# A change to a kernel

A Trainium2 kernel in raw Bass. Each change is traced through the code before it is run; then its result is given, and at the end why.

## The inputs

From the reference program:

~~~python
D_MODEL = 2048
BATCH = 1
SEQ = 256
DEPTH = 1
GRID_W = 64
CTX_LEN = 256
N_MIXERS = 3
N_MOD = 6
EPS = 1e-6
NEG_INF = -1e30
D_FF = 5632
FFN_CONV = 3
CHUNK = 128
A_WIDTH = 2 * D_MODEL
A_GROUPS = 16
NA_HEADS = 16
NA_HEAD_DIM = D_MODEL // NA_HEADS
NA_KH_MAX = 8
NA_KW = 16
RNN_WIDTH = D_MODEL
RNN_HEADS = 16
RNN_HEAD_DIM = RNN_WIDTH // RNN_HEADS
RNN_CONV = 4
RG_C = 8.0
N_A_LAYERS = (DEPTH + N_MIXERS - 1) // N_MIXERS
N_B_LAYERS = (DEPTH + N_MIXERS - 2) // N_MIXERS
N_C_LAYERS = (DEPTH + N_MIXERS - 3) // N_MIXERS
DEPTH_2 = 2
CHUNK_2 = 64
N_META = 16
ROPE_THETA = 500000.0
NORM_EPS = 1e-5
N_A_LAYERS_2 = DEPTH_2 // 2
N_B_LAYERS_2 = DEPTH_2 - N_A_LAYERS_2
A_HEADS = 8
A_HEAD_DIM = D_MODEL // (2 * A_HEADS)
A_ROT = A_HEAD_DIM // 4
A_QBLOCK = 128
B_HEAD_DIM = 64
B_Q_HEADS = D_MODEL // B_HEAD_DIM
B_KV_HEADS = 4
B_GROUP = B_Q_HEADS // B_KV_HEADS
B_ROT = B_HEAD_DIM // 4
WINDOW = 128
WINDOW_CHUNKS = WINDOW // CHUNK_2
_drawn_inputs = setup_inputs
def setup_inputs(seed=0):
    out = dict(first_inputs(seed))
    for name, value in second_inputs(seed + 1).items():
        if name != "x":
            out[name + "_2"] = value
    return out
def setup_inputs(seed=0):
    import zlib
    import numpy as np
    out = dict(_drawn_inputs(seed))
    spreads = {}
    factors = {'ffn_conv_b': 3.44,
     'a_norm_2': 3.418,
     'a_lambda_q2_2': 3.05,
     'a_subln_2': 6.989,
     'kv_norm_2': 8.0,
     'b_norm_2': 8.0,
     'b_sinks_2': 8.0,
     'final_norm_2': 2.751}
    for name, (base, spread) in spreads.items():
        noise = np.random.default_rng([zlib.crc32(name.encode()), seed]).standard_normal(out[name].shape)
        drawn = base * np.exp(spread * noise) if base else spread * noise
        out[name] = jnp.asarray(drawn.astype(out[name].dtype))
    for name, factor in factors.items():
        out[name] = (out[name] * factor).astype(out[name].dtype)
    return out
~~~

## The kernel

This version passes the check below. Parts that the changes do not touch are left out, as marked.

~~~python
from contextlib import ExitStack
import concourse.bass as bass
from concourse import mybir
F32 = mybir.dt.float32
F32R = mybir.dt.float32r
ALU = mybir.AluOpType
ACT = mybir.ActivationFunctionType
AX = mybir.AxisListType
P = 128
D = 2048
T = 256
NM = 16
L = T + NM
KT = D // P
# ... lines 15 to 22 left out
BLK = ((0, 128), (128, 16), (144, 128))
# ... lines 24 to 28 left out
G_FFN = []
# ... lines 30 to 33 left out
G_A = _g
G_GATE = G_A + 12
G_AOUT = G_GATE + 4
G_KV = G_AOUT + 4
# ... lines 38 to 43 left out
QUAD_AT = tuple(12 + 3 * n for n in range(16))
Q_TURN_AT = (10, 20, 26, 35)
O_TURN_AT = (44, 50, 59, 66)
TURN_BANK = (2, 3, 4)
def quads(t, step):
    return [n for n, a in enumerate(QUAD_AT) if a + step == t]
def due(t, step, items=True, before=True):
# ... lines 51 to 57 left out
KB = 1024
BASE = 16512
O_RAW, O_HI, O_LO = BASE, BASE + 32 * KB, BASE + 48 * KB
O_XT = BASE + 64 * KB
O_V = BASE + 98 * KB
O_W = BASE + 130 * KB
O_ACC = BASE + 164 * KB
O_H = BASE + 180 * KB
O_ADA = BASE + 196 * KB
# ... lines 67 to 75 stand in the diff
    def __call__(self, ins):
        self.n += 1
        ins.then_inc(self.sem, 1)
        self.eng.wait_ge(self.sem, self.base + self.n)
def units_before(G):
    return 8 * G - 64
def program(nc, a, out):
    with ExitStack() as ctx:
        sems = {}
        def sem(name):
            if name not in sems:
                sems[name] = ctx.enter_context(nc.semaphore(name))
            return sems[name]
        def place(name, shape, off, dt=F32):
            return nc.alloc_sbuf_tensor_at(name, shape, dt, offset=off)
        raw = place("raw", [P, 4, 2, 2, 512], O_RAW)
        rawv = place("rawv", [P, 4, D], O_RAW)
        whi = place("whi", [P, 4, 2, 512], O_HI, F32R)
        wlo = place("wlo", [P, 4, 2, 512], O_LO, F32R)
        xth = place("xth", [P, KT, T], O_XT, F32R)
        xtl = place("xtl", [P, KT, T], O_XT + 17408, F32R)
        xmh = place("xmh", [P, KT, L], O_XT, F32R)
        xml = place("xml", [P, KT, L], O_XT + 17408, F32R)
# ... lines 99 to 107 left out
        acc = place("acc", [P, 2, D], O_ACC)
# ... lines 109 to 119 left out
        ntmp = place("ntmp", [P, 2, L], O_V + 16 * KB)
        dg = place("dg", [P, 3, P], O_V + 21 * KB)
        junk = place("junk", [P, D], O_V + 24 * KB)
        bcast = place("bcast", [P, D], O_W + 24 * KB)
        hm = place("hm", [P, D], O_ACC)
# ... lines 125 to 136 left out
        on = place("on", [P, 256], O_V + 26176)
# ... lines 138 to 146 left out
        bxh = place("bxh", [P, KT, T], O_W, F32R)
        bxl = place("bxl", [P, KT, T], O_W + 17408, F32R)
# ... lines 149 to 151 left out
        kk = place("kk", [P, 4, L], O_V)
        kt1 = place("kt1", [P, 2, L], O_V + 4352)
        kt2 = place("kt2", [P, 2, L], O_V + 6528)
        tabB = place("tabB", [P, 2, L], O_V + 8704)
        rotB = place("rotB", [P, P], O_V + 10880)
        kd = place("kd", [P, 4, L], O_ACC)
        vb = place("vb", [P, 3, 256], O_ACC + 4352)
        maskB = place("maskB", [P, 2, L], O_ACC + 10 * KB)
        sinkb = place("sinkb", [P, 32], O_ACC + 9600)
        tabq = place("tabq", [P, 2, 2, 16], O_ACC + 9728)
# ... lines 162 to 170 left out
        ident = place("ident", [P, P], O_S)
        ones = place("ones", [P, P], O_S + 512)
        cols = place("cols", [P, 114], O_S + 1024)
        mcol = place("mcol", [P, 4, KT], O_S + 1536)
        acol = place("acol", [P, KT], O_S + 1792)
        ccol = place("ccol", [P, KT], O_S + 1856)
        st = place("st", [P, 160], O_S + 1920)
# ... lines 178 to 183 stand in the diff
        ld = [sem(f"slab{i}_loaded") for i in range(4)]
        ada_used = sem("ada01_used")
        hi_ready, lo_ready, unit_used = sem("hi_ready"), sem("lo_ready"), sem("unit_used")
# ... lines 187 to 193 left out
        ada_w, ada_b = a["ada_w"][0], a["ada_b"]
# ... lines 195 to 197 left out
        def _(sp):
            def slab(G, q, w, k, col):
                if isinstance(G, int) and G == G_IN:
                    sp.wait_ge(ada_used, 4 * (G - 1) + q + 1)
                else:
                    sp.wait_ge(lo_ready, units_before(G) - 8 + 2 * q + 2)
                dst = raw[:, q].rearrange("p u k n -> p (u k) n")
                sp.dma_start(dst, tiles(w)[k][:, :, bass.ds(col, 512)]).then_inc(ld[q], 16)
# ... lines 206 to 212 stand in the diff
                        for q in range(4):
                            if loop:
                                sp.wait_ge(ada_used, 16 * j + 4 * i + q - 3)
                            src = ada_w[bass.ds(i * 512 + q * 128, 128), j * D:(j + 1) * D]
                            sp.dma_start(rawv[:, q], src).then_inc(ld[q], 16)
                    if loop:
                        with sp.Fori(i0, 4) as i:
# ... lines 220 to 225 stand in the diff
            with sp.Fori(0, 8) as c:
# ... lines 227 to 259 left out
        def _(pool):
# ... lines 261 to 267 left out
            def acc_start(j, slot, n):
                pool.memset(acc[:, slot], 0.0).then_inc(sem("acc_zeroed"), 1)
                pool.wait_ge(sem("acc_zeroed"), n + 1)
                if n:
                    pool.wait_ge(sem("acc_started"), 16 * n)
                pool.dma_start(acc[0:1, slot], ada_b[:, j * D:(j + 1) * D]).then_inc(sem("acc_started"), 16)
# ... lines 274 to 286 left out
            def rsqrt(name, cin, cout, w, scale, eps, parts=P):
                x, y = st[0:parts, cin:cin + w], st[0:parts, cout:cout + w]
# ... lines 289 to 313 stand in the diff
                rsqrt(name, cin, cin + 4, n, 1.0 / D, eps)
            for i in range(ITEMS):
                pool.wait_ge(sem("oss"), i + 1)
                x, y = st[:, 100:101], st[:, 101:102]
                pool.tensor_scalar(x, x, 1.0 / 256, EPS2, ALU.mult, ALU.add).then_inc(sem("ors1"), 1)
# ... lines 319 to 322 left out
            pool.wait_ge(sem("kk_ready"), 1)
# ... lines 324 to 326 left out
                                   kk[64 * e:64 * e + 64, 0:2, :]).then_inc(sem("kd_ready"), 16)
# ... lines 328 to 330 left out
        def _(act):
            def load(dst, src, name):
                act.dma_start(dst, src).then_inc(sem(name), 16)
            def cast(G, r, first=False):
                if r % 2 == 0:
                    act.wait_ge(ld[r // 2], G * 16 + 16)
                if not first:
                    act.wait_ge(unit_used, units_before(G) + (r - 3))
                act.activation(whi[:, r % 4], raw[:, r // 2, r % 2], ACT.Copy).then_inc(hi_ready, 1)
            def sums(name, srcs, cin):
                for b, src in enumerate(srcs):
                    w = src.shape[0]
                    if b:
# ... lines 344 to 364 stand in the diff
                    act.activation(v[:, bass.ds(c, 1), tok, :], ps[:, 2 * par + tok:2 * par + tok + 1, :],
                                   ACT.Gelu_apprx_tanh).then_inc(sem("v_ready"), 1)
                    act.wait_ge(sem("v_ready"), c * 2 + (tok + 1))
                    act.activation(utmp[:, None, :], v[:, bass.ds(c, 1), tok, :], ACT.Square,
# ... lines 369 to 374 stand in the diff
            def ws_load(c):
# ... lines 376 to 440 left out
            act.wait_ge(unit_used, units_before(G_OUT + 8))
# ... lines 442 to 450 stand in the diff
                                   scale=cw[:, 1, bass.ds(blk + n, 1)]).then_inc(sem(fsem), 1)
            def value_out(F):
                act.wait_ge(unit_used, units_of(F) + 16)
# ... lines 454 to 457 left out
            for p, ((f0, nf), (gu, gd)) in enumerate(zip(FPARTS, G_FFN)):
                ubase = units_before(gu) - 16 * f0
                units_of = lambda F, ub=ubase: F * 16 + ub
                def pair(f, first=False):
                    F = f + f0
                    for t in range(16):
# ... lines 464 to 467 left out
                        if t == 11:
                            act.wait_ge(unit_used, units_of(F) + 8)
                            act.wait_ge(sem("hs_done"), F)
                            taps(yg, 0, F * 4, "yg_ready")
# ... lines 472 to 478 stand in the diff
                for t in range(8 * nf):
# ... lines 480 to 483 left out
                    if p == 0 and t == 10:
                        act.wait_ge(sem("m5_spread"), 4)
                        for n in range(4):
                            act.activation(acc[:, 0, n * 512:n * 512 + 512], ps[:, 4 + n, :], ACT.Copy)\
# ... lines 488 to 493 stand in the diff
# ... lines 494 to 497 left out
            for i, name in enumerate(("a_lambda_q1_2", "a_lambda_k1_2", "a_lambda_q2_2", "a_lambda_k2_2")):
# ... lines 499 to 505 stand in the diff
# ... lines 506 to 545 left out
            def heads(j, items=True, before=True):
                for t in range(24):
                    if items:
                        group_act(j, t, before)
                    if t == 11:
                        banks_out(3 * j, G_A + (3 * j + 1), ACT.Copy, qs, "bank_read")
# ... lines 552 to 558 stand in the diff
# ... lines 559 to 577 left out
            with act.Fori(1, 4) as j:
                for r in range(8):
                    if r == 3:
# ... lines 581 to 602 stand in the diff
                    act.wait_ge(sem("b_max"), n + 1)
                    act.activation(st[:, 136:140], st[:, 132:136], ACT.Exp).then_inc(sem("b_sexp"), 1)
# ... lines 605 to 614 left out
            def pair_out(n, func, dst, done):
                for tok in range(2):
                    if tok == 0:
                        act.wait_ge(sem("pair_done"), n + 1)
                    else:
                        act.wait_ge(unit_used, units_before(G_B + n + 1))
# ... lines 621 to 629 stand in the diff
# ... lines 630 to 652 left out
        def _(dve):
            def lo(G, r):
                dve.wait_ge(hi_ready, units_before(G) + (r + 1))
                dve.tensor_tensor(wlo[:, r % 4], raw[:, r // 2, r % 2], whi[:, r % 4].bitcast(F32),
                                  ALU.subtract).then_inc(lo_ready, 1)
            def ada_add(k, kt, half, slot):
# ... lines 659 to 662 left out
                dve.scalar_tensor_tensor(out=y, in0=ada[:, half], scalar=ccol[:, bass.ds(kt, 1)], in1=y,
                                         op0=ALU.mult, op1=ALU.add).then_inc(ada_step, 1)
            def diagonals(name, col, blocks):
                dve.wait_ge(sem("rs"), RS_AT[name])
# ... lines 667 to 723 stand in the diff
# ... lines 724 to 735 left out
            def us_lo(c):
                dve.wait_ge(sem("ush_ready"), c * 2 + 2)
                for tok in range(2):
                    dve.tensor_tensor(usl[:, bass.ds(c * 4, 4), tok * P:tok * P + P],
# ... lines 740 to 746 stand in the diff
                        dve.wait_ge(sem("ssv"), 16)
                        dve.tensor_reduce(st[:, 8:10], st[:, 64:80].rearrange("p (c t) -> p t c", t=2), AX.X,
                                          ALU.add).then_inc(sem("ssv_ready"), 1)
# ... lines 750 to 771 left out
            for n in range(4):
                for t in range(16):
# ... lines 774 to 780 left out
                    if n and t == 3:
                        dve.wait_ge(unit_used, units_before(G_OUT) + 16 * n)
                        dve.wait_ge(sem("x_loaded"), 32)
                        if n == 1:
                            dve.wait_ge(sem("m2b_ready"), 4)
                        residual(n - 1, (n - 1) % 2, acc[:, 0], "resid", 0)
# ... lines 787 to 799 stand in the diff
            dve.wait_ge(sem("mred"), 4)
            own(dve.tensor_copy(mcol[:, 3], ps[:, 1, 0:KT]))
# ... lines 802 to 809 stand in the diff
                    dve.scalar_tensor_tensor(out=y[:, n, 1:T], in0=ps[:, bank + n, 0:T - 1],
                                             scalar=cw[:, 0, bass.ds(blk + n, 1)], in1=y[:, n, 1:T],
                                             op0=ALU.mult, op1=ALU.add).then_inc(sem("tap_" + ysem), 1)
# ... lines 813 to 827 left out
            for p, ((f0, nf), (gu, gd)) in enumerate(zip(FPARTS, G_FFN)):
                def pair(f, first=False):
                    F = f + f0
                    for t in range(16):
# ... lines 832 to 836 left out
                        if t == 6 and not first:
# ... lines 838 to 844 stand in the diff
                with dve.Fori(1, nf) as f:
                    pair(f)
                for t in range(8 * nf):
# ... lines 848 to 852 left out
                    if n and r == 3:
                        dve.wait_ge(unit_used, units_before(gd) + 2 * nf * n)
                        if p == 0 and n == 1:
                            dve.wait_ge(sem("m5b_ready"), 4)
                        residual(n - 1, (n - 1) % 2, acc[:, 0], "resid_f", 8 * p)
# ... lines 858 to 863 stand in the diff
                dve.scalar_tensor_tensor(out=h[:, b, :], in0=h[:, b, :], scalar=st[:, 28 + b:29 + b], in1=bcast[:, :],
# ... lines 865 to 870 left out
            for i in range(2):
                own(dve.tensor_tensor(lamv[0:1, 4, :], lamv[0:1, 2 * i, :], lamv[0:1, 2 * i + 1, :], ALU.mult))
# ... lines 873 to 885 stand in the diff
# ... lines 886 to 928 left out
            def heads(j, items=True, before=True):
                for t in range(24):
# ... lines 931 to 939 stand in the diff
# ... lines 940 to 971 left out
            with dve.Fori(1, 4) as j:
                for r in range(8):
                    if r == 6:
                        y_add(j - 1)
# ... lines 976 to 996 stand in the diff
# ... lines 997 to 1036 left out
                                             op0=ALU.add, op1=ALU.mult).then_inc(sem("pair_read"), 1)
                dve.wait_ge(sem("pair_read"), j * 2 + 10)
                dve.tensor_tensor(gb2[:, :, :], gb2[:, :, :], ob[:, j, :, :], ALU.mult).then_inc(sem("gb_prod"), 1)
            def ob_lo(j):
                dve.wait_ge(sem("obh_ready"), j + 1)
                for tok in range(2):
                    ins = dve.scalar_tensor_tensor(
                        out=obl[:, 4 * j:4 * j + 4, tok * P:tok * P + P],
                        in0=ps[:, 5 + tok, :].rearrange("p (k q) -> p k q", q=P), scalar=0.5,
# ... lines 1046 to 1051 stand in the diff
                if n >= 0 and n < 4 and t % 8 in (4, 5):
                    tok = t % 8 - 4
                    dve.wait_ge(sem("pair_read"), n * 2 + tok + 1)
# ... lines 1055 to 1076 left out
        def _(pe):
# ... lines 1078 to 1081 left out
                        pe.wait_ge(sem("pair_read"), chunk * 2 + tok - 1)
# ... lines 1083 to 1088 left out
                        mm.then_inc(sem("pair_done"), 1)
                mm.then_inc(unit_used, 1)
            def chan_unit(G, r, xh, xl, n_tok, bank, first, last, chunk=None, counted=False):
                pe.wait_ge(lo_ready, units_before(G) + (r + 1))
                for c in range(4):
# ... lines 1094 to 1099 left out
                                           start=first and i == 0 and n == 0, stop=last and i == 1 and n == 2)
# ... lines 1101 to 1115 stand in the diff
                                   start=True, stop=True)
                mm.then_inc(sem("mred"), 1)
            def row_all(slot, done):
                for n in range(4):
# ... lines 1120 to 1139 stand in the diff
            with pe.Fori(1, 4) as i:
# ... lines 1141 to 1204 left out
            for i in range(4):
                mm = pe.transpose(ps[:, 0, 88 * i:88 * i + 88], crow[:, i, :], ident[0:88, 0:88])
# ... lines 1207 to 1213 stand in the diff
                    F = f + f0
# ... lines 1215 to 1219 left out
                    else:
# ... lines 1221 to 1227 stand in the diff
                    elif first and p == 1:
# ... lines 1229 to 1237 left out
                for t in range(8 * nf):
# ... lines 1239 to 1248 left out
                        pe.wait_ge(sem("htl_ready"), f0 + r // 2 + 1)
# ... lines 1250 to 1261 stand in the diff
                    pe.wait_ge(sem("a_w"), it + 1)
# ... lines 1263 to 1303 left out
            def swap_halves(j, q):
# ... lines 1305 to 1310 stand in the diff
                mm.then_inc(sem("rot"), 1)
# ... lines 1312 to 1317 stand in the diff
                    chan_unit(*at(G_A + j * 3, t), xmh, xml, L, 0, t % 8 == 0, t % 8 == 7, chunk, True)
# ... lines 1319 to 1348 left out
            with pe.Fori(2, 4) as j:
# ... lines 1350 to 1363 stand in the diff
            for b, (c0, w) in enumerate(BLK):
                bank, col = ((6, 0), (6, 256), (7, 0))[b]
# ... lines 1366 to 1373 stand in the diff
# ... lines 1374 to 1401 left out
            def turn(src, done):
                for tok in range(2):
                    for i in range(4):
# ... lines 1405 to 1410 stand in the diff
                    turn(qx, "q_turned")
# ... lines 1412 to 1450 left out
    tabq = np.zeros((P, 2, 2, 2 * half))
    for i, b in enumerate(XB):
        c0 = BLK[b][0]
# ... lines 1454 to 1470 left out
~~~

## The check

Each version is built for the chip and then run in the instruction-level simulator with its race detector on. The run must end, and the outputs must be finite and agree with the reference within bounds. A version can fail by a data race, a semaphore race, a deadlock, NaN or inf, wrong values, a read of memory that it has not written, or a refusal by the build. The simulator fills memory that was never written with NaN and refuses most reads of bytes that still belong to an earlier tile.

## Change 1, to the kernel above

~~~diff
--- before.py
+++ after.py
@@ -67,9 +67,12 @@
 O_S = BASE + 204 * KB
 def at(G, t):
     return G + t // 8, t % 8
-TILES0 = {"n1": 0, "n2": 16, "a": 32, "b": 48, "b2": 64}
+TILES0 = {"n1": 0, "n2": 16, "a": 32, "b": 48}
 RS_AT = {"n1": 1, "v": 2, "n2": 3, "f": 4, "a": 5, "b": 6, "z": 7}
 DG_AT = {"n1": 1, "n2": 2, "a": 3, "b": 4}
+def tiles_at(t, lead):
+    t -= lead
+    return range(4) if t == 0 else range(2 * t + 2, 2 * t + 4) if 0 < t < 7 else ()
 class Own:
     def __init__(self, eng, sem, base=0):
         self.eng, self.sem, self.base, self.n = eng, sem, base, 0
@@ -178,6 +181,8 @@
         neghalf = place("neghalf", [P, 8], O_S + 2560)
         rows = place("rows", [96, 6, P], O_V)
         crow = place("crow", [88, 4, P], O_V)
+        crows = place("crows", [16, P], O_V + 3 * KB)
+        brow = place("brow", [1, 2, D], O_W)
         ps = ctx.enter_context(nc.psum_tensor("ps", [P, 8, 512], F32))
         C_C, C_G0, C_G1, C_AN, C_KVN, C_BN = (slice(16 * i, 16 * i + 16) for i in range(6))
         C_BS, C_SUB = 96, 112
@@ -206,7 +211,7 @@
             def chunk(G, w, k0, col):
                 for q in range(4):
                     slab(G, q, w, k0 + q, col)
-            sp.dma_start(h[:, :, :], a["x"][0].rearrange("(b p) n -> p b n", p=P)).then_inc(sem("x_loaded"), 16)
+            sp.dma_start(crows[:, :], a["c"][0].rearrange("(r q) -> r q", q=P)).then_inc(sem("c_loaded"), 16)
             for j in range(2):
                 for i0, loop in (((0, False), (1, True)) if j == 0 else ((0, True),)):
                     def four(i):
@@ -220,6 +225,7 @@
                             four(i)
                     else:
                         four(i0)
+                        sp.dma_start(h[:, :, :], a["x"][0].rearrange("(b p) n -> p b n", p=P)).then_inc(sem("x_loaded"), 16)
             chunk(G_IN, w_in, 0, GW)
             with sp.Fori(1, 8) as c:
                 chunk(G_IN + c, w_in, 0, c * 512 + GW)
@@ -289,25 +295,23 @@
                 pool.tensor_scalar(x, x, scale, eps, ALU.mult, ALU.add).then_inc(sem("rs1"), 1)
                 pool.wait_ge(sem("rs1"), RS_AT[name])
                 pool.tensor_tensor(y, x, neghalf[0:parts, 0:w], ALU.pow).then_inc(sem("rs"), 1)
-            acc_start(0, 0, 0)
-            acc_start(1, 1, 1)
             pool.wait_ge(sem("ss_n1"), 2)
             rsqrt("n1", 0, 4, 2, 1.0 / D, EPS1)
             pool.wait_ge(sem("mred"), 1)
-            acc_start(2, 0, 2)
+            acc_start(2, 0, 0)
             stream_ada(2, 0)
             pool.wait_ge(sem("mred"), 2)
-            acc_start(3, 1, 3)
+            acc_start(3, 1, 1)
             stream_ada(3, 16, 0, 2)
             pool.wait_ge(sem("ssv_ready"), 1)
             rsqrt("v", 8, 12, 2, 1.0 / GW, EPS1)
             stream_ada(3, 16, 2)
             pool.wait_ge(sem("mred"), 3)
-            acc_start(4, 1, 4)
+            acc_start(4, 1, 2)
             stream_ada(4, 32)
             pool.wait_ge(sem("ss_n2"), 2)
             rsqrt("n2", 16, 20, 2, 1.0 / D, EPS1)
-            acc_start(5, 0, 5)
+            acc_start(5, 0, 3)
             stream_ada(5, 48)
             for name, cin, n, eps in (("f", 24, 2, EPS1), ("a", 32, 3, EPS2)):
                 pool.wait_ge(sem("ss_" + name), n)
@@ -344,21 +348,23 @@
                         act.wait_ge(sem("ss_" + name), b)
                     act.activation(junk[0:w, :], src, ACT.Square,
                                    accum_out=st[0:w, cin + b:cin + b + 1]).then_inc(sem("ss_" + name), 1)
-            def spread(name, n, xh):
-                for k in range(KT):
-                    act.wait_ge(sem("ntmp"), TILES0[name] + k + 1)
-                    act.activation(xh[:, k, 0:n], ntmp[:, k % 2, 0:n], ACT.Copy).then_inc(sem("nh"), 1)
+            def spread(name, t, dests, lead=4):
+                for k in tiles_at(t, lead):
+                    for e, (n, xh) in enumerate(dests):
+                        i = k * len(dests) + e
+                        act.wait_ge(sem("ntmp"), TILES0[name] + i + 1)
+                        act.activation(xh[:, k, 0:n], ntmp[:, i % 2, 0:n], ACT.Copy).then_inc(sem("nh"), 1)
+            act.wait_ge(sem("c_turned"), 1)
+            act.activation(ccol[:, :], ps[:, 2, 0:KT], ACT.Silu).then_inc(sem("ccol_ready"), 1)
+            load(brow[:, :, :], ada_b[:, 0:2 * D].rearrange("o (j n) -> o j n", n=D), "bias_loaded")
             vecs = (a["c"][0], a["norm_g"][0, 0], a["norm_g"][0, 1], a["a_norm_2"][0], a["kv_norm_2"], a["b_norm_2"][0])
             for i, src in enumerate(vecs):
                 load(rows[16 * i:16 * i + 16, 0, :], src.rearrange("(r q) -> r q", q=P), "rows_loaded")
             load(rows[0:16, 1, :], a["a_b_s"][0], "rows_loaded")
             load(rows[16:18, 1, :], a["a_subln_2"][0].rearrange("(r q) -> r q", q=P), "rows_loaded")
-            act.wait_ge(sem("cols_ready"), 1)
-            act.activation(ccol[:, :], cols[:, C_C], ACT.Silu).then_inc(sem("ccol_ready"), 1)
             act.wait_ge(sem("x_loaded"), 16)
             act.wait_ge(sem("const_ready"), 3)
             sums("n1", [h[:, 0, :], h[:, 1, :]], 0)
-            spread("n1", T, xth)
             def v_out(c, par):
                 act.wait_ge(unit_used, c * 8 + 8)
                 for tok in range(2):
@@ -369,6 +375,8 @@
                                    accum_out=st[:, bass.ds(c * 2 + (64 + tok), 1)]).then_inc(sem("ssv"), 1)
             def v_chunk(c, par, first=False):
                 for r in range(8):
+                    if isinstance(c, int):
+                        spread("n1", c * 8 + r, [(T, xth)], 0)
                     if r == 3 and not first:
                         v_out(c - 1, 1 - par)
                     cast(G_IN + c, r, first and r < 4)
@@ -442,9 +450,10 @@
             for i in range(3):
                 load(crow[:, i, :], a["ffn_conv_w"][0, i].rearrange("(r q) -> r q", q=P), "crow_loaded")
             load(crow[:, 3, :], a["ffn_conv_b"][0].rearrange("(r q) -> r q", q=P), "crow_loaded")
+            for t in range(4):
+                cast(G_FFN[0][0], t)
             act.wait_ge(sem("resid"), 8)
             sums("n2", [h[:, 0, :], h[:, 1, :]], 16)
-            spread("n2", T, xth)
             def taps(y, bank, blk, fsem):
                 for n in range(4):
                     act.activation(y[:, n], ps[:, bank + n, 0:T], ACT.Identity, bias=cw[:, 3, bass.ds(blk + n, 1)],
@@ -472,7 +481,10 @@
                         if t == 13:
                             act.wait_ge(sem("yg_done"), F + 1)
                             act.activation(sg[:, :, :], yg[:, :, :], ACT.Silu).then_inc(sem("sg_ready"), 1)
-                        cast(*at(gu + f * 2, t))
+                        if first and p == 0:
+                            spread("n2", t, [(T, xth)])
+                        if not (first and p == 0 and t < 4):
+                            cast(*at(gu + f * 2, t))
                 pair(0, True)
                 with act.Fori(1, nf) as f:
                     pair(f)
@@ -488,6 +500,8 @@
                                .then_inc(sem("m5b_ready"), 1)
                     cast(*at(gd, t))
             load(bcast[:, :], a["final_g"].rearrange("(o n) -> o n", o=1).broadcast_to([P, D]), "bcast_loaded")
+            for t in range(4):
+                cast(G_A, t)
             act.wait_ge(sem("resid_f"), 24)
             sums("f", [h[:, 0, :], h[:, 1, :]], 24)
             load(hm[0:NM, :], a["meta_tokens_2"], "meta_loaded")
@@ -499,7 +513,6 @@
                 load(lamv[0:1, i, :], a[name], "lamv_loaded")
             load(tabA[:, :, :], a["tab_a"], "tabA_loaded")
             load(rotA[:, :], a["rot_a"], "tabA_loaded")
-            spread("a", L, xmh)
             act.wait_ge(sem("lam_sum"), 1)
             act.activation(st[0:1, 116:118], st[0:1, 114:116], ACT.Exp).then_inc(sem("lam_exp"), 1)
             def banks_out(n, G, func, dst, done):
@@ -552,7 +565,10 @@
                     if t == 19:
                         banks_out(3 * j + 1, G_A + (3 * j + 2), ACT.Copy, ks, "bank_read")
                     item_act(t, j, items, before)
-                    cast(*at(G_A + j * 3, t))
+                    if not items:
+                        spread("a", t, [(L, xmh)])
+                    if items or t > 3:
+                        cast(*at(G_A + j * 3, t))
             heads(0, False, False)
             heads(1, True, False)
             with act.Fori(2, 4) as j:
@@ -581,22 +597,15 @@
                         y_out(j - 1)
                     cast(G_AOUT + j, r)
             y_out(3)
+            for r in range(4):
+                cast(G_KV, r)
             act.wait_ge(sem("y_added"), 12)
             load(tabB[:, :, :], a["tab_b"], "tabB_loaded")
             load(rotB[:, :], a["rot_b"], "tabB_loaded")
             sums("b", [h[:, 0, :], hm[0:NM, :], h[:, 1, :]], 48)
-            spread("b", L, xmh)
-            spread("b2", T, bxh)
-            for r in range(8):
+            for r in range(4, 8):
+                spread("b", r, [(L, xmh), (T, bxh)])
                 cast(G_KV, r)
-            act.wait_ge(unit_used, units_before(G_KV + 1))
-            load(tabq[:, :, :, :], a["tab_q"], "tabq_loaded")
-            load(sinkb[:, :], a["b_sinks_2"].broadcast_to([P, 32]), "tabq_loaded")
-            act.activation(kk[:, :, :], ps[:, 0:4, 0:L], ACT.Copy).then_inc(sem("kk_raw"), 1)
-            act.wait_ge(sem("vb_turned"), 1)
-            for b, (c0, w) in enumerate(BLK):
-                cp = act.activation(vb[0:w, b, :], ps[0:w, (6, 6, 7)[b], (0, 256, 0)[b]:(0, 256, 0)[b] + 256], ACT.Copy)
-            cp.then_inc(sem("vb_ready"), 1)
             def quad_act(t):
                 for n in quads(t, 4):
                     nk = (144, L)[n // 2 % 2]
@@ -621,9 +630,22 @@
                     act.activation(dst[:, tok, :], ps[:, tok, :], func, scale=0.5 if func == ACT.Tanh else 1.0)\
                        .then_inc(sem(done), 1)
             for t in range(72):
+                spread("b", t + 8, [(L, xmh), (T, bxh)])
+                if t == 3:
+                    act.wait_ge(unit_used, units_before(G_KV + 1))
+                    act.activation(kk[:, :, :], ps[:, 0:4, 0:L], ACT.Copy).then_inc(sem("kk_raw"), 1)
+                    load(tabq[:, :, :, :], a["tab_q"], "tabq_loaded")
+                    load(sinkb[:, :], a["b_sinks_2"].broadcast_to([P, 32]), "tabq_loaded")
+                if t == 4:
+                    act.wait_ge(sem("vb_turned"), 1)
+                    for b, (c0, w) in enumerate(BLK):
+                        bank, col = ((6, 0), (6, 256), (7, 0))[b]
+                        cp = act.activation(vb[0:w, b, :], ps[0:w, bank, col:col + 256], ACT.Copy)
+                    cp.then_inc(sem("vb_ready"), 1)
                 if t % 8 == 3 and t > 8:
                     n = t // 8 - 1
                     if n < 4:
+                        act.wait_ge(sem("kd_ready"), 64)
                         pair_out(n, ACT.Copy, qx, "pair_read")
                     else:
                         pair_out(n, ACT.Tanh, gb1, "gb_ready")
@@ -667,57 +689,75 @@
                 for i, w in enumerate(blocks):
                     d = dve.tensor_scalar(dg[0:w, i, 0:w], ident[0:w, 0:w], st[0:w, col + i:col + i + 1], None, ALU.mult)
                 d.then_inc(sem("dg"), 1)
-            def spread(name, n, xh, xl, gain, shift):
-                def low(k):
-                    dve.wait_ge(sem("nh"), TILES0[name] + k + 1)
-                    dve.tensor_tensor(xl[:, k, 0:n], ntmp[:, k % 2, 0:n], xh[:, k, 0:n].bitcast(F32),
+            def spread(name, t, dests, lead=4):
+                m = len(dests)
+                def low(i):
+                    n, xh, xl = dests[i % m][0:3]
+                    k = i // m
+                    dve.wait_ge(sem("nh"), TILES0[name] + i + 1)
+                    dve.tensor_tensor(xl[:, k, 0:n], ntmp[:, i % 2, 0:n], xh[:, k, 0:n].bitcast(F32),
                                       ALU.subtract).then_inc(sem("nl"), 1)
-                for k in range(KT):
-                    dve.wait_ge(sem("nt"), TILES0[name] + k + 1)
-                    if k > 1:
-                        dve.wait_ge(sem("nl"), TILES0[name] + k - 1)
-                    src = ps[:, 4 + k % 4, 0:n]
-                    if shift is None:
-                        ins = dve.tensor_scalar(ntmp[:, k % 2, 0:n], src, gain[:, k:k + 1], None, ALU.mult)
-                    else:
-                        ins = dve.tensor_scalar(ntmp[:, k % 2, 0:n], src, gain[:, k:k + 1], shift[:, k:k + 1],
-                                                ALU.mult, ALU.add)
-                    ins.then_inc(sem("ntmp"), 1)
-                    if k:
-                        low(k - 1)
-                low(KT - 1)
+                for k in tiles_at(t, lead):
+                    for e, (n, xh, xl, gain, shift) in enumerate(dests):
+                        i = k * m + e
+                        dve.wait_ge(sem("nt"), TILES0[name] + k + 1)
+                        if i > 1:
+                            dve.wait_ge(sem("nl"), TILES0[name] + i - 1)
+                        src, dst = ps[:, 4 + k % 4, 0:n], ntmp[:, i % 2, 0:n]
+                        if e:
+                            src = ps[:, 4 + k % 4, 0:2 * (P + NM)].rearrange("p (b q) -> p b q", q=P + NM)[:, :, 0:P]
+                            dst = dst.rearrange("p (b q) -> p b q", q=P)
+                        if shift is None:
+                            ins = dve.tensor_scalar(dst, src, gain[:, k:k + 1], None, ALU.mult)
+                        else:
+                            ins = dve.tensor_scalar(dst, src, gain[:, k:k + 1], shift[:, k:k + 1], ALU.mult, ALU.add)
+                        ins.then_inc(sem("ntmp"), 1)
+                        if i:
+                            low(i - 1)
+                if KT - 1 in tiles_at(t, lead):
+                    low(KT * m - 1)
             own = Own(dve, sem("dve_own"))
-            dve.wait_ge(sem("cols_turned"), 1)
-            dve.tensor_copy(cols[:, :], ps[:, 0, 0:114]).then_inc(sem("cols_ready"), 1)
             dve.wait_ge(sem("ccol_ready"), 1)
             for j in range(2):
-                dve.wait_ge(sem("acc_started"), 16 * (j + 1))
                 def four(i, j):
                     for q in range(4):
                         dve.wait_ge(ld[q], i * 16 + (64 * j + 16))
                         if not isinstance(i, int) or i + j + q:
                             dve.wait_ge(ada_used, i * 4 + (16 * j + q))
-                        dve.scalar_tensor_tensor(out=acc[:, j], in0=rawv[:, q], scalar=ccol[:, bass.ds(i * 4 + q, 1)],
-                                                 in1=acc[:, j], op0=ALU.mult, op1=ALU.add).then_inc(ada_used, 1)
+                        if isinstance(i, int) and q == 0:
+                            dve.tensor_scalar(acc[:, j], rawv[:, q], ccol[:, 0:1], None, ALU.mult).then_inc(ada_used, 1)
+                        else:
+                            dve.scalar_tensor_tensor(out=acc[:, j], in0=rawv[:, q], scalar=ccol[:, bass.ds(i * 4 + q, 1)],
+                                                     in1=acc[:, j], op0=ALU.mult, op1=ALU.add).then_inc(ada_used, 1)
                 four(0, j)
+                dve.wait_ge(sem("bias_loaded"), 16)
+                dve.wait_ge(ada_used, 16 * j + 4)
+                own(dve.tensor_tensor(acc[0:1, j], acc[0:1, j], brow[0:1, j], ALU.add))
                 with dve.Fori(1, 4) as i:
                     four(i, j)
-            diagonals("n1", 4, (P, P))
+                if j == 0:
+                    dve.wait_ge(sem("cols_turned"), 1)
+                    dve.tensor_copy(cols[:, :], ps[:, 0, 0:114]).then_inc(sem("cols_ready"), 1)
+                    diagonals("n1", 4, (P, P))
             dve.wait_ge(sem("cols_ready"), 1)
             dve.wait_ge(sem("mred"), 2)
             own(dve.tensor_copy(mcol[:, 0:2], ps[:, 1, 0:32].rearrange("p (m k) -> p m k", k=KT)))
             dve.scalar_tensor_tensor(out=acol[:, :], in0=mcol[:, 1], scalar=1.0, in1=cols[:, C_G0],
                                      op0=ALU.add, op1=ALU.mult).then_inc(sem("gain_n1"), 1)
             dve.wait_ge(sem("gain_n1"), 1)
-            spread("n1", T, xth, xtl, acol, mcol[:, 0])
-            dve.wait_ge(sem("acc_started"), 48)
+            n1_dests = [(T, xth, xtl, acol, mcol[:, 0])]
             def v_chunk(c):
                 for r in range(8):
+                    if isinstance(c, int):
+                        spread("n1", c * 8 + r, n1_dests, 0)
+                    if isinstance(c, int) and c + r == 0:
+                        dve.wait_ge(sem("acc_started"), 16)
                     lo(G_IN + c, r)
                     if r % 2 == 0:
                         ada_add(c * 2 + r // 4, c * 2 + r // 4, r // 2 % 2, 0)
             v_chunk(0)
-            with dve.Fori(1, 8) as c:
+            v_chunk(1)
+            with dve.Fori(2, 8) as c:
                 v_chunk(c)
             def u_mix(c):
                 for tok in range(2):
@@ -740,7 +780,7 @@
                                       ps[:, 6 + tok, :].rearrange("p (k q) -> p k q", q=P),
                                       ush[:, bass.ds(c * 4, 4), tok * P:tok * P + P].bitcast(F32),
                                       ALU.subtract).then_inc(sem("usl_ready"), 1)
-            dve.wait_ge(sem("acc_started"), 64)
+            dve.wait_ge(sem("acc_started"), 32)
             def u_chunk(c, first=False):
                 for r in range(8):
                     if first and r == 4:
@@ -787,13 +827,15 @@
                     lo(*at(G_OUT, 16 * n + t))
                     step = t - t // 4
                     if n == 1 and t == 0:
-                        dve.wait_ge(sem("acc_started"), 80)
+                        dve.wait_ge(sem("acc_started"), 48)
                     if n in (1, 2) and t % 4 != 3:
                         ada_add(32 + 6 * (n - 1) + step // 2, 6 * (n - 1) + step // 2, step % 2, 1)
                     if n == 3 and t < 8:
                         ada_add(32 + 12 + t // 2, 12 + t // 2, t % 2, 1)
             dve.wait_ge(unit_used, units_before(G_OUT + 8))
             residual(3, 1, acc[:, 0], "resid", 0)
+            for t in range(4):
+                lo(G_FFN[0][0], t)
             dve.wait_ge(sem("conv_turned"), 1)
             dve.tensor_copy(cw[:, :, :].rearrange("p i b -> p (i b)"), ps[:, 0, 0:352]).then_inc(sem("cw_ready"), 1)
             diagonals("n2", 20, (P, P))
@@ -802,8 +844,7 @@
             dve.scalar_tensor_tensor(out=acol[:, :], in0=mcol[:, 3], scalar=1.0, in1=cols[:, C_G1],
                                      op0=ALU.add, op1=ALU.mult).then_inc(sem("gain_n2"), 1)
             dve.wait_ge(sem("gain_n2"), 1)
-            spread("n2", T, xth, xtl, acol, mcol[:, 2])
-            dve.wait_ge(sem("acc_started"), 96)
+            dve.wait_ge(sem("acc_started"), 64)
             def side_taps(y, bank, blk, ysem, F, done):
                 dve.wait_ge(sem(ysem), F * 4 + 4)
                 for n in range(4):
@@ -838,7 +879,10 @@
                             h_lo(F - 1, f - 1)
                         if t == 11:
                             side_taps(yg, 0, F * 4, "yg_ready", F, "yg_done")
-                        lo(*at(gu + f * 2, t))
+                        if first and p == 0:
+                            spread("n2", t, [(T, xth, xtl, acol, mcol[:, 2])])
+                        if not (first and p == 0 and t < 4):
+                            lo(*at(gu + f * 2, t))
                         if p == 0 and t % 2 == 0:
                             ada_add(f * 4 + (48 + t // 4), f * 4 + t // 4, t // 2 % 2, 0)
                 pair(0, True)
@@ -858,6 +902,8 @@
                     lo(*at(gd, t))
             dve.wait_ge(unit_used, units_before(G_A))
             residual(3, 1, acc[:, 0], "resid_f", 16)
+            for t in range(4):
+                lo(G_A, t)
             dve.wait_ge(sem("rs"), RS_AT["f"])
             dve.wait_ge(sem("bcast_loaded"), 16)
             for b in range(2):
@@ -873,13 +919,10 @@
                 own(dve.tensor_reduce(st[0:1, 114 + i:115 + i], lamv[0:1, 4, :], AX.X, ALU.add))
             dve.tensor_scalar(st[:, 112:114], cols[:, C_SUB:C_SUB + 2], 0.4, None, ALU.mult).then_inc(sem("lam_sum"), 1)
             diagonals("a", 36, (P, NM, P))
-            spread("a", L, xmh, xml, cols[:, C_AN], None)
             dve.wait_ge(sem("lam_exp"), 1)
             dve.wait_ge(sem("lam_sum"), 1)
             own(dve.tensor_tensor(st[0:1, 118:119], st[0:1, 117:118], st[0:1, 116:117], ALU.subtract))
             dve.tensor_scalar(st[0:1, 119:120], st[0:1, 118:119], -0.2, None, ALU.add).then_inc(sem("nlam"), 1)
-            dve.wait_ge(sem("nlam_ps"), 1)
-            own(dve.tensor_copy(st[:, 111:112], ps[:, 4, 0:1]))
             def rope(j, q):
                 x = (qs, ks)[q // 2][0:32, q % 2 * 2:q % 2 * 2 + 2, :]
                 n = j * 4 + q
@@ -931,9 +974,16 @@
                     if t == 0 and items:
                         rope(j - 1, 3)
                     item_dve(t, j, items, before)
+                    if not items and t == 12:
+                        dve.wait_ge(sem("nlam_ps"), 1)
+                        own(dve.tensor_copy(st[:, 111:112], ps[:, 4, 0:1]))
+                        dve.tensor_copy(st[:, 119:120], st[:, 111:112]).then_inc(sem("lam_read"), 1)
                     if t - 4 in ROPE_AT:
                         rope(j, ROPE_AT.index(t - 4))
-                    lo(*at(G_A + j * 3, t))
+                    if not items:
+                        spread("a", t, [(L, xmh, xml, cols[:, C_AN], None)])
+                    if items or t > 3:
+                        lo(*at(G_A + j * 3, t))
             heads(0, False, False)
             heads(1, True, False)
             with dve.Fori(2, 4) as j:
@@ -976,21 +1026,24 @@
                     lo(G_AOUT + j, r)
             y_add(3)
             own4 = Own(dve, sem("dve_own_b"))
+            for r in range(4):
+                lo(G_KV, r)
             diagonals("b", 52, (P, NM, P))
-            spread("b", L, xmh, xml, cols[:, C_KVN], None)
+            b_dests = [(L, xmh, xml, cols[:, C_KVN], None), (T, bxh, bxl, cols[:, C_BN], None)]
             own4(dve.memset(maskB[:, :, :], 0.0))
             for p0, p1, c0, c1, b in ((0, 64, 64, 128, 0), (0, 64, 208, L, 1), (64, 128, 0, 64, 1)):
                 own4(dve.memset(maskB[p0:p1, b, c0:c1], NEG))
-            spread("b2", T, bxh, bxl, cols[:, C_BN], None)
-            for r in range(8):
+            for r in range(4, 8):
+                spread("b", r, b_dests)
                 lo(G_KV, r)
-            dve.wait_ge(sem("kk_raw"), 1)
-            dve.wait_ge(sem("tabB_loaded"), 32)
-            own4(dve.tensor_tensor(kt1[:, :, :], kk[:, 0:2, :], tabB[:, 0:1, :].broadcast_to([P, 2, L]), ALU.mult))
-            dve.wait_ge(sem("rotb"), 1)
-            own4(dve.tensor_tensor(kt2[:, :, :], ps[:, 4:6, 0:L], tabB[:, 1:2, :].broadcast_to([P, 2, L]), ALU.mult))
-            dve.tensor_tensor(kk[:, 0:2, :], kt1[:, :, :], kt2[:, :, :], ALU.add).then_inc(sem("kk_ready"), 1)
-            dve.wait_ge(sem("tabq_loaded"), 32)
+            def rope_k():
+                dve.wait_ge(sem("kk_raw"), 1)
+                dve.wait_ge(sem("tabB_loaded"), 32)
+                own4(dve.tensor_tensor(kt1[:, :, :], kk[:, 0:2, :], tabB[:, 0:1, :].broadcast_to([P, 2, L]), ALU.mult))
+                dve.wait_ge(sem("rotb"), 1)
+                own4(dve.tensor_tensor(kt2[:, :, :], ps[:, 4:6, 0:L], tabB[:, 1:2, :].broadcast_to([P, 2, L]), ALU.mult))
+                dve.tensor_tensor(kk[:, 0:2, :], kt1[:, :, :], kt2[:, :, :], ALU.add).then_inc(sem("kk_ready"), 1)
+                dve.wait_ge(sem("tabq_loaded"), 32)
             qv = qx[:, :, :].rearrange("p t (h d) -> p t h d", d=BH)
             def quad_dve(t):
                 for n in quads(t, 4):
@@ -1046,6 +1099,9 @@
                         in1=obh[:, 4 * j:4 * j + 4, tok * P:tok * P + P].bitcast(F32), op0=ALU.mult, op1=ALU.subtract)
                 ins.then_inc(sem("obl_ready"), 1)
             for t in range(72):
+                spread("b", t + 8, b_dests)
+                if t == 4:
+                    rope_k()
                 n = t // 8 - 1
                 if n < 4:
                     quad_dve(t)
@@ -1101,15 +1157,24 @@
                     if last and c < 3 and counted:
                         mm.then_inc(bank_done, 1)
                 mm.then_inc(unit_used, 1)
-            def turned_norm(name, srcs, n, xnl):
-                pe.wait_ge(sem("dg"), DG_AT[name])
-                for k in range(KT):
-                    if k >= 4:
-                        pe.wait_ge(sem("ntmp"), TILES0[xnl] + k - 3)
-                    for i, (src, c0, w, d) in enumerate(srcs):
-                        mm = pe.matmul(ps[:, 4 + k % 4, c0:c0 + w], src[0:w, k * P:k * P + P], dg[0:w, d, 0:w],
-                                       start=True, stop=True)
-                    mm.then_inc(sem("nt"), 1)
+            def turned_tile(name, k):
+                if k == 0:
+                    pe.wait_ge(sem("dg"), DG_AT[name])
+                steps = 1 + (name == "b")
+                if k >= 4:
+                    pe.wait_ge(sem("ntmp"), TILES0[name] + steps * (k - 3))
+                srcs = ((h[:, 0], 0, P), (h[:, 1], P, P))
+                if name in "ab":
+                    srcs = ((h[:, 0], 0, P), (hm[:, :], P, NM), (h[:, 1], P + NM, P))
+                for d, (src, c0, w) in enumerate(srcs):
+                    mm = pe.matmul(ps[:, 4 + k % 4, c0:c0 + w], src[0:w, k * P:k * P + P], dg[0:w, d, 0:w],
+                                   start=True, stop=True)
+                mm.then_inc(sem("nt"), 1)
+            def normed(name, r):
+                if r < 6:
+                    turned_tile(name, 2 * r + 4)
+                    turned_tile(name, 2 * r + 5)
+                pe.wait_ge(sem("nl"), TILES0[name] + (1 + (name == "b")) * (2 * r + 2))
             def column(slot, bank, c0):
                 for b in range(KT):
                     mm = pe.matmul(ps[:, bank, c0 + b:c0 + b + 1], acc[:, slot, b * P:b * P + P], ones[:, 0:1],
@@ -1120,20 +1185,23 @@
                     pe.matmul(ps[:, 4 + n, :], ones[:, :], acc[:, slot, n * 512:n * 512 + 512],
                               start=True, stop=True).then_inc(sem(done), 1)
             pe.wait_ge(sem("const_ready"), 3)
+            pe.wait_ge(sem("c_loaded"), 16)
+            pe.transpose(ps[:, 2, 0:16], crows[:, :], ident[0:16, 0:16]).then_inc(sem("c_turned"), 1)
             pe.wait_ge(sem("rows_loaded"), 16 * 8)
             pe.transpose(ps[:, 0, 0:96], rows[0:96, 0, :], ident[0:96, 0:96])
             pe.transpose(ps[:, 0, 96:114], rows[0:18, 1, :], ident[0:18, 0:18]).then_inc(sem("cols_turned"), 1)
             pe.wait_ge(ada_used, 16)
             column(0, 1, 0)
+            for k in range(4):
+                turned_tile("n1", k)
             pe.wait_ge(ada_used, 32)
             column(1, 1, 16)
-            turned_norm("n1", [(h[:, 0], 0, P, 0), (h[:, 1], P, P, 1)], T, "n1")
             def v_chunk(c, par, first=False):
                 if not first:
                     pe.wait_ge(sem("v_ready"), c * 2 - 2)
                 for r in range(8):
                     if first and par == 0:
-                        pe.wait_ge(sem("nl"), TILES0["n1"] + 2 * r + 2)
+                        normed("n1", r)
                     tok_unit(G_IN + c, r, xth, xtl, 2 * r, 2 * par, r == 0, r == 7)
             v_chunk(0, 0, True)
             v_chunk(1, 1, True)
@@ -1207,7 +1275,8 @@
             mm.then_inc(sem("conv_turned"), 1)
             pe.wait_ge(ada_step, 96)
             column(1, 1, 0)
-            turned_norm("n2", [(h[:, 0], 0, P, 0), (h[:, 1], P, P, 1)], T, "n2")
+            for k in range(4):
+                turned_tile("n2", k)
             pe.wait_ge(sem("cw_ready"), 1)
             for p, ((f0, nf), (gu, gd)) in enumerate(zip(FPARTS, G_FFN)):
                 def pair(f, first=False):
@@ -1221,7 +1290,7 @@
                         pe.wait_ge(sem("yg_done"), F)
                     for r in range(8):
                         if first and p == 0:
-                            pe.wait_ge(sem("nl"), TILES0["n2"] + 2 * r + 2)
+                            normed("n2", r)
                         chan_unit(gu + f * 2, r, xth, xtl, T, 0, r == 0, r == 7)
                     if first and p == 0:
                         pass
@@ -1250,12 +1319,8 @@
                     tok_unit(*at(gd, t), hth, htl, 2 * r, 2 * (n % 2), r == 0, r == 2 * nf - 1)
             pe.wait_ge(sem("x2_ready"), 2)
             pe.wait_ge(sem("meta_loaded"), 16)
-            turned_norm("a", [(h[:, 0], 0, P, 0), (hm[:, :], P, NM, 1), (h[:, 1], P + NM, P, 2)], L, "a")
-            pe.wait_ge(sem("nlam"), 1)
-            pe.wait_ge(sem("nl"), TILES0["a"] + 13)
-            pe.matmul(ps[:, 4, 0:1], ones[0:1, :], st[0:1, 119:120], start=True, stop=True).then_inc(sem("nlam_ps"), 1)
-            pe.wait_ge(sem("nl"), TILES0["a"] + 16)
-            pe.wait_ge(sem("tabA_loaded"), 32)
+            for k in range(4):
+                turned_tile("a", k)
             def item_pe(t, j, items=True, before=True):
                 for i, back in due(t, 2, items, before):
                     it, b = (j - back) * 6 + i, i % 3
@@ -1305,6 +1370,8 @@
                 pe.wait_ge(sem("bank_read"), j * 12 + 4 * (q // 2 + 1))
                 if not isinstance(j, int) or j * 4 + q:
                     pe.wait_ge(sem("rope_read"), j * 4 + q)
+                else:
+                    pe.wait_ge(sem("lam_read"), 1)
                 for i in range(2):
                     mm = pe.matmul(ps[:, 4 + i, 0:L], rotA[:, :], (qs, ks)[q // 2][0:32, q % 2 * 2 + i, :],
                                    start=True, stop=True)
@@ -1312,6 +1379,13 @@
             def heads(j, items=True, before=True):
                 for t in range(24):
                     item_pe(t, j, items, before)
+                    if not items and t < 8:
+                        normed("a", t)
+                    if not items and t == 8:
+                        pe.wait_ge(sem("nlam"), 1)
+                        pe.matmul(ps[:, 4, 0:1], ones[0:1, :], st[0:1, 119:120], start=True, stop=True)\
+                          .then_inc(sem("nlam_ps"), 1)
+                        pe.wait_ge(sem("tabA_loaded"), 32)
                     if t in ROPE_AT:
                         swap_halves(j, ROPE_AT.index(t))
                     chunk = None if isinstance(j, int) and j * 3 + t // 8 == 0 else j * 3 + t // 8
@@ -1350,14 +1424,13 @@
                 out_chunk(j)
             y_turn(3)
             pe.wait_ge(sem("y_added"), 12)
-            turned_norm("b", [(h[:, 0], 0, P, 0), (hm[:, :], P, NM, 1), (h[:, 1], P + NM, P, 2)], L, "b")
-            pe.wait_ge(sem("nl"), TILES0["b"] + 16)
-            turned_norm("b", [(h[:, 0], 0, P, 0), (h[:, 1], P, P, 2)], T, "b2")
+            for k in range(4):
+                turned_tile("b", k)
             for r in range(8):
+                normed("b", r)
                 chan_unit(G_KV, r, xmh, xml, L, 0, r == 0, r == 7)
             pe.wait_ge(sem("kk_raw"), 1)
             pe.wait_ge(sem("tabB_loaded"), 32)
-            pe.wait_ge(sem("nl"), TILES0["b2"] + 16)
             for i in range(2):
                 mm = pe.matmul(ps[:, 4 + i, 0:L], rotB[:, :], kk[:, i, :], start=True, stop=True)
             mm.then_inc(sem("rotb"), 1)
@@ -1366,8 +1439,6 @@
                 for i in range(2):
                     mm = pe.transpose(ps[0:w, bank, col + i * P:col + i * P + P], kk[:, 2 + i, c0:c0 + w], ident[:, :])
             mm.then_inc(sem("vb_turned"), 1)
-            pe.wait_ge(sem("vb_ready"), 1)
-            pe.wait_ge(sem("kd_ready"), 64)
             def quad_pe(t):
                 for n in quads(t, 2):
                     tok = n // 2 % 2
@@ -1405,6 +1476,12 @@
                         mm = pe.transpose(ps[:, 5 + tok, i * P:i * P + P], src[:, tok, i * P:i * P + P], ident[:, :])
                 mm.then_inc(sem(done), 1)
             for t in range(72):
+                if t == QUAD_AT[0]:
+                    pe.wait_ge(sem("vb_ready"), 1)
+                    pe.wait_ge(sem("kd_ready"), 64)
+                if t == Q_TURN_AT[0]:
+                    pe.wait_ge(sem("kk_ready"), 1)
+                    pe.wait_ge(sem("vb_ready"), 1)
                 quad_pe(t)
                 if t in Q_TURN_AT:
                     pe.wait_ge(sem("qrope_own"), Q_TURN_AT.index(t) * 6 + 6)
~~~

### Trace

1. Hunks in order.
 - Tables: `TILES0` loses "b2"; `tiles_at` is new.
 - Places: `crows` at O_V+3 KB and `brow` at O_W.
 - SP: loads `crows` first; x is loaded after the first `four`.
 - Pool: two `acc_start` calls go, the others are renumbered 0 to 3.
 - ACT: `spread` goes tile by tile; `ccol` comes from bank 2; `brow` load; early casts for G_FFN, G_A and G_KV; the kk and vb copies move into the 72-step loop.
 - DVE: the same `spread` form; a bias add; `v_chunk(1)` peeled; nlam read at t 12; `rope_k`.
 - PE: `turned_tile`/`normed` interleaved with units; new waits on `lam_read`, `vb_ready`, `kd_ready`, `kk_ready`.

2. New places. `rows` takes 6·128·4 = 3072 bytes at O_V, so `crows` (512 bytes at 3072) starts where it ends. `crow` is 2048 bytes. `brow` is 16 KB at O_W, below `bcast` at 24 KB. Other early tenants of O_W are left out. No printed overlap is live.

3. Is `ccol` right? PE waits `const_ready` 3 and `c_loaded` 16, then transposes [16,128] into `ps[:, 2, 0:16]`. ACT waits `c_turned` and applies Silu. Row r of c becomes column r, as `cols[:, C_C]` had it. Bank 2 is next written by PE chunk 1, long after ACT has supplied casts. Closed.

4. Who initialises `acc` now? For i=0, q=0 the line `dve.tensor_scalar(acc[:, j], rawv[:, q], ccol[:, 0:1], None, ALU.mult)` overwrites the whole slot. Each later step waits on `ada_used`. After four steps: `bias_loaded` 16, `ada_used` 16j+4, then `own(...)` adds the bias and waits. PE `column` waits 16 and 32, hence after the bias. The Trainium skill warns that same-engine Vector read-after-write needs a semaphore; each link here has one.

5. Counts of `acc_started`. Pool calls use n = 0,1,2,3, so totals are 16, 32, 48, 64; DVE waits 16, 32, 48, 64. Slot 0 is zeroed after `mred` 1 and slot 1 after `mred` 2, when the columns have been read. These agree.

6. x and n1 startup. SP issues x once (only j=0, non-loop). ACT waits `x_loaded`, pool makes `rs`, DVE runs `diagonals("n1")` between j=0 and j=1, PE waits `dg` 1. `cols_turned` depends only on row loads (8 loads, 128), issued by ACT before it waits for x. No cycle.

7. Tile schedule n1, lead 0. `tiles_at` gives 0..3, then pairs 4,5 up to 14,15 at t=6. PE makes 0..3 beforehand and `normed(r)` makes 2r+4, 2r+5. At r=0 tile 4 waits ntmp 1 and tile 5 ntmp 2; nl 2 comes from `low(1)` at i=2. At r=3 PE makes tiles 10 and 11 and needs nl 8: `low(7)` runs at i=8, t=3. At r=7 nl 16 comes from the closing `low(15)` at t=6. The buffer `ntmp[:, i % 2]` is rewritten only after nl i-1, so after ACT and DVE have read it. It holds.

8. Could lead 4 with casts deadlock (n2, a)? Units 0..3 are cast and lowered beforehand. Cast 4 waits for unit 0; that needs nl 2, and both ACT and DVE run the t=4 spread before cast/lo 4. Middle: t=7, cast needs units 0..3, nl 8; `low(7)` occurs at i=8 in the t=7 spread; tiles 8 and 9 come from `normed(2)`. Last: t=10 needs units 0..6, nl 14; `low(13)` is at i=14, t=10, tiles from `normed(5)`. No cycle. The early cast 3 waits for all previous units, which PE finishes without it.

9. Banks and overlays in n2. Value units in banks 4..7 come after nl 16, so DVE has read all tiles. `h_lo` starts in pair 1, and ACT `taps` at t=11 waits for the eight gate units. Whatever hidden buffer lies over `ntmp`, these writes follow the spread.

10. nlam. PE at t=8 has seen nl 16, waits `nlam` and writes bank 4. DVE at t=12 copies it to `st[:, 111:112]` under `own`, then copies on with `lam_read`; PE's first `swap_halves` waits for that before reusing bank 4. ROPE_AT is left out, but the first swap also needs `bank_read` from ACT t=11, so DVE t=12 is reachable: lo 11 needs only unit 8. The write to `st[:, 119]` follows PE's read through `nlam_ps`. Closed.

11. Merged b. Two destinations give i = 2k+e, base 48. Tile 4 waits ntmp 48+2, both reads of tile 0. The second source is columns 0..287 viewed as 2×144, cut to 128: columns 0..127 and 144..271, all written. The destination 256 is split 2×128 to match. `normed` waits nl 48+2(2r+2); r=7 needs 32, reached by `low(31)` at t+8=10. DVE takes one PSUM input per instruction, as the skill's PSUM page allows.

12. b across the loop. Cast of G_B 0 waits for KV units 0..4, nl 20: `low(19)` is at i=20, tile 10, spread 8 at t=0, before that cast. At t=2 the need is unit 6, nl 28, also met. ACT t=3 copies kk after unit 7. PE then makes rotb in banks 4,5 and vb in 6,7 after nl 32. DVE `rope_k` at t=4 finds rotb ahead of PE's loop. PE has passed `kk_raw` before G_B writes banks 0,1.

13. The removed PE waits on `vb_ready`/`kd_ready` return at t=12, and bank reuse at t=10 is held by `kk_ready` and `vb_ready`. `kd`/`vb` overlay `hm` (8 KB at O_ACC): both are written after PE has finished tile 15. ACT's `kd_ready` 64 at t=11 keeps `qx` off kk while the copies read it. `tabq` ends at 9984, below `maskB` at 10240. `kd_ready` needs `kk_ready` from DVE t=4, so there is no circle.

14. The peeled `v_chunk(1)` passes integers to `ada_add`, as chunk 0 does; its wait lines are left out. `Own` counts grow in Python order outside device loops.

15. Nothing found fails. The riskiest new access is the b tile read twice from one bank, closed by `TILES0[name] + steps * (k - 3)`. The remaining doubt is hidden overlays. The forecast is a pass.

Verdict before the run: it passes the check (chance of passing: 77 in 100).

### Result

The version passed the check.

## Why change 1 passed

A near version failed with a data race:

~~~text
RaceCondition: Single-core race (core 0)
WRITE(qx_120) without proper synchronization with prior op READ(kk_110) that updates kd_ready to 32, but this WRITE only waited on kd_ready >= 0. The prior op is SDMA packets on SWDGE queue 0 (qPoolDynamic) engines 0,1,2,3,4,5,6,7,8,9,10,11,12,13,14,15 (#133 on engine 0).
Prior Instruction I-1434 :  PL DMACopy out=[dt.float32@kd_115_set+69632:[[1088, 64], [544, 2], [1, 272]]] in=[dt.float32@kk_110_set:[[1088, 64], [272, 2], [1, 272]]] queue=qPoolDynamic mode=Copy oob_is_err=True cce_op=AluOpType.bypass single_packet=False ant_dge_precooked=False  update:S[kd_ready]+=16
[cut]
~~~

From that version to this one:

~~~diff
--- before.py
+++ after.py
@@ -646,4 +646,5 @@
                     n = t // 8 - 1
                     if n < 4:
+                        act.wait_ge(sem("kd_ready"), 64)
                         pair_out(n, ACT.Copy, qx, "pair_read")
                     else:
~~~

The weak place is `pair_out(n, ACT.Copy, qx, "pair_read")` on ACT, whose first trip is t = 11, n = 0. The message shows that its `qx` write and the Pool copies' reads of `kk` share bytes; the placement of `qx` is not printed.

In the kernel before the change, PE ran `pe.wait_ge(sem("kd_ready"), 64)` ahead of its 72-step loop. `pair_out` waits for `pair_done`, which PE raises in its units, so the `qx` write came after all four copies (4 × 16 = 64). The change moves that PE wait to `t == QUAD_AT[0]`, which is 12. The units behind the first `pair_done` come earlier, so `pair_done` no longer implies that the copies have finished.

`act.wait_ge(sem("kd_ready"), 64)` restores the order directly on the writer. The near version differs by that line alone. Its message names `WRITE(qx_120)` against `READ(kk_110)` by a Pool DMA that takes `kd_ready` to 32, with the write having waited only on `kd_ready >= 0`.

The wait closes no circle: the copies need `kk_ready`, which DVE gives at t = 4. The rule comes from the message and from the DMA page of the Trainium skill: only the full semaphore count shows that a transfer has ended.

The trace in hindsight. Step 13 decided it: the `kd_ready` wait at t = 11 "keeps qx off kk while the copies read it", which is the pair the near version's message names.

Steps 6 and 10 have a false phrase. Step 6 says `cols_turned` "depends only on row loads". PE also waits `const_ready` 3 and `c_loaded` 16 before those transposes, and ACT issues the row loads after `c_turned`. None of these needs x, so its finding of no cycle stands. Step 10's "lo 11 needs only unit 8" is one too high in the count that steps 8 and 12 use: cast 11 waits for eight units, 0 to 7, so its finding that DVE t = 12 is reachable stands.

Step 9 on the value units' banks, step 10 on `ROPE_AT` and step 14 on `ada_add` rested on left-out lines. The pass settles step 15's doubt about hidden overlays for the simulator only; a chip run is not run.

To carry over. When a change moves a semaphore wait on a DMA later on one engine, list the writes on other engines that were ordered through it, and check that each overlaid write is still ordered after the DMA, for instance by a wait for the DMA's full count, its own or one on another engine that it is ordered after.
